# A change to a kernel

A Trainium2 kernel in raw Bass. Each change is traced through the code before it is run; then its result is given, and at the end why.

## The inputs

From the reference program:

~~~python
D_MODEL = 1024
BATCH = 1
SEQ = 512
DEPTH = 2
DEC_BATCH = 1
DEC_SEQ = 32
PAST_LEN = 256
CHUNK = 64
Q_BLOCK = 128
N_HEADS = 8
HEAD_DIM = 64
V_DIM = 2 * HEAD_DIM
ATTN_QK = N_HEADS * HEAD_DIM
ATTN_V = N_HEADS * V_DIM
D_LRU = D_MODEL
LRU_BLOCKS = 16
LRU_BW = D_LRU // LRU_BLOCKS
CONV_W = 4
LRU_C = 8.0
D_FF = 4 * D_MODEL
EPS = 1e-6
NEG = -1e30
IN_SIZES = (ATTN_QK, ATTN_QK, ATTN_QK, ATTN_QK, ATTN_V, D_LRU, D_LRU, D_MODEL, D_MODEL)
D_IN = 4 * ATTN_QK + ATTN_V + 2 * D_LRU + 2 * D_MODEL
kernel_name = "hybrid_diffattn_rglru_streaming_step"
_drawn_inputs = setup_inputs
def setup_inputs(seed: int = 0) -> dict:
    key = jax.random.key(seed)
    ks = jax.random.split(key, 32)
    f32 = jnp.float32
    nrm = lambda k, s, sc: jax.random.normal(k, s, f32) * sc
    gain = lambda k, s: 1.0 + 0.05 * jax.random.normal(k, s, f32)
    u = jax.random.uniform(ks[20], (DEPTH, D_LRU), f32, 0.9, 0.999)
    a_base = u ** (1.0 / LRU_C)
    lru_lambda = jnp.log(a_base) - jnp.log1p(-a_base)
    return {
        'x_prompt': nrm(ks[0], (BATCH, SEQ, D_MODEL), 1.0),
        'x_sample': nrm(ks[1], (DEC_BATCH, DEC_SEQ, D_MODEL), 1.0),
        'cache_k': nrm(ks[2], (DEPTH, DEC_BATCH, PAST_LEN, 2 * N_HEADS, HEAD_DIM), 1.0),
        'cache_v': nrm(ks[3], (DEPTH, DEC_BATCH, PAST_LEN, N_HEADS, V_DIM), 1.0),
        'state_conv': nrm(ks[4], (DEPTH, DEC_BATCH, CONV_W - 1, D_LRU), 1.0),
        'state_lru': nrm(ks[5], (DEPTH, DEC_BATCH, D_LRU), 0.5),
        'w_in': nrm(ks[6], (DEPTH, D_MODEL, D_IN), D_MODEL ** -0.5),
        'lambda_q1': nrm(ks[7], (DEPTH, HEAD_DIM), 0.1),
        'lambda_k1': nrm(ks[8], (DEPTH, HEAD_DIM), 0.1),
        'lambda_q2': nrm(ks[9], (DEPTH, HEAD_DIM), 0.1),
        'lambda_k2': nrm(ks[10], (DEPTH, HEAD_DIM), 0.1),
        'g_sub': gain(ks[11], (DEPTH, V_DIM)),
        'conv_w': nrm(ks[12], (DEPTH, CONV_W, D_LRU), CONV_W ** -0.5),
        'conv_b': nrm(ks[13], (DEPTH, D_LRU), 0.01),
        'w_rg': nrm(ks[14], (DEPTH, LRU_BLOCKS, LRU_BW, LRU_BW), LRU_BW ** -0.5),
        'b_rg': nrm(ks[15], (DEPTH, D_LRU), 0.01),
        'w_ig': nrm(ks[16], (DEPTH, LRU_BLOCKS, LRU_BW, LRU_BW), LRU_BW ** -0.5),
        'b_ig': nrm(ks[17], (DEPTH, D_LRU), 0.01),
        'lru_lambda': lru_lambda,
        'w_branch_attn': nrm(ks[18], (DEPTH, ATTN_V, D_MODEL), ATTN_V ** -0.5),
        'w_branch_lru': nrm(ks[19], (DEPTH, D_LRU, D_MODEL), D_LRU ** -0.5),
        'w_out': nrm(ks[21], (DEPTH, D_MODEL, D_MODEL), D_MODEL ** -0.5),
        'w_up': nrm(ks[22], (DEPTH, D_MODEL, D_FF), D_MODEL ** -0.5),
        'w_down': nrm(ks[23], (DEPTH, D_FF, D_MODEL), D_FF ** -0.5),
        'g_mix_pre': gain(ks[24], (DEPTH, D_MODEL)),
        'g_mix_post': gain(ks[25], (DEPTH, D_MODEL)),
        'g_mlp_pre': gain(ks[26], (DEPTH, D_MODEL)),
        'g_mlp_post': gain(ks[27], (DEPTH, D_MODEL)),
    }
def setup_inputs(seed=0):
    import zlib
    import numpy as np
    out = dict(_drawn_inputs(seed))
    spreads = {}
    factors = {'lambda_q2': 3.328, 'b_rg': 29.665, 'b_ig': 8.0}
    for name, (base, spread) in spreads.items():
        noise = np.random.default_rng([zlib.crc32(name.encode()), seed]).standard_normal(out[name].shape)
        drawn = base * np.exp(spread * noise) if base else spread * noise
        out[name] = __import__('jax').numpy.asarray(drawn.astype(out[name].dtype))
    for name, factor in factors.items():
        out[name] = (out[name] * factor).astype(out[name].dtype)
    return out
~~~

## The kernel

This version passes the check below. Parts that the changes do not touch are left out, as marked.

~~~python
import math
from contextlib import ExitStack
import concourse.bass as bass
from concourse import mybir
P = 128
ALU = mybir.AluOpType
ACT = mybir.ActivationFunctionType
F32 = mybir.dt.float32
F32R = mybir.dt.float32r
EPS = 1e-6
NHEAD = 8
HD = 64
VD = 128
# ... lines 14 to 16 left out
NS = 32
NP_ = 512
NT = NS + NP_
HT = NT // 2
PAST = 256
NKS = PAST + NS
# ... lines 23 to 28 left out
T_GB, T_WA, T_WL, T_WO, T_MLP = 48, 56, 64, 72, 80
(R_GPRE, R_GPOST, R_MPRE, R_MPOST, R_CW, R_CB, R_BR, R_BI, R_LAM, R_SC, R_SL) = (0, 1, 2, 3, 4, 8, 9, 10, 11, 12, 15)
NEG_DIST = 2.6e32
# ... lines 32 to 42 stand in the diff
    eng.wait_ge(sem, value)
class TileNo:
    def __init__(self, value, slot, hi=None, held=None, deep=False):
# ... lines 46 to 50 left out
def hybrid_encoder(nc, A, out):
    DEPTH = A["w_in"].shape[0]
    with ExitStack() as ctx:
        base = (nc.sbuf_base + 31) // 32 * 32
        arena = {}
        def at(name, shape, dt, offset):
            size = 4
            for s in shape[1:]:
                size *= s
            assert offset + size <= nc.sbuf_usable_end, (name, offset + size)
            arena[name] = (offset, size)
            return nc.alloc_sbuf_tensor_at(name, shape, dt, offset=offset)
# ... lines 63 to 73 left out
        def sem(name):
            return ctx.enter_context(nc.semaphore(name))
        TILE = NT * 4
# ... lines 77 to 81 left out
        S_AT = room(14592)
# ... lines 83 to 86 left out
        bias_s = sb("bias_s", [NS, 2, NKS])
# ... lines 88 to 107 left out
        BIG = room(4 * KT * TILE)
        O = at("O", [P, KT, NT], F32, BIG)
        o_lo = at("o_lo", [P, KT, NT], F32R, BIG)
        L = at("L", [P, KT, NT], F32, BIG + KT * TILE)
        l_lo = at("l_lo", [P, KT, NT], F32R, BIG + KT * TILE)
        GA = at("GA", [P, KT, NT], F32, BIG + 2 * KT * TILE)
        m_lo = at("m_lo", [P, KT, NT], F32R, BIG + 2 * KT * TILE)
# ... lines 115 to 119 left out
        V_AT = room(5 * 256 * 4 * 2 + 8192)
        v_hi = at("v_hi", [P, 5, 2, VD], F32R, V_AT)
        v_lo = at("v_lo", [P, 5, 2, VD], F32R, V_AT + 5120)
        pk_hi = at("pk_hi", [P, 2, PAST], F32R, V_AT + 10240)
        pk_lo = at("pk_lo", [P, 2, PAST], F32R, V_AT + 12288)
        pv_hi = at("pv_hi", [P, 2, 2 * VD], F32R, V_AT + 14336)
# ... lines 126 to 135 stand in the diff
        R_AT = room(7 * 552 * 4)
# ... lines 137 to 142 stand in the diff
        acc_y = at("acc_y", [P, NT], F32, R_AT + TILE)
        sq = at("sq", [P, 2, NT], F32, R_AT + 2 * TILE)
        rn = at("rn", [P, NT], F32, R_AT + 4 * TILE)
# ... lines 146 to 154 left out
        PX = ctx.enter_context(nc.psum_tensor("PX", [P, 4, 512], F32))
# ... lines 156 to 170 left out
        v_bank_done, v_hi_ready, v_lo_ready = sem("v_bank_done"), sem("v_hi_ready"), sem("v_lo_ready")
        stored = [sem("stored0"), sem("stored1")]
        v_stored = sem("v_stored")
        past_landed, past_turned, pk_hi_ready, pk_lo_ready, pv_hi_ready, pv_lo_ready = map(
            sem, ("past_landed", "past_turned", "pk_hi_ready", "pk_lo_ready", "pv_hi_ready", "pv_lo_ready"))
        bias_ready, scores_done, biased, max_ready, exp_done, norm_step, p_ready = map(
            sem, ("bias_ready", "scores_done", "biased", "max_ready", "exp_done", "norm_step", "p_ready"))
        p_turned, pt_hi_ready, pt_lo_ready, pv_done, o_placed = map(
            sem, ("p_turned", "pt_hi_ready", "pt_lo_ready", "pv_done", "o_placed"))
        o_squared, o_ssq, o_rs, o_normed, o_hi_ready, o_lo_ready = map(
            sem, ("o_squared", "o_ssq", "o_rs", "o_normed", "o_hi_ready", "o_lo_ready"))
        wg_zero, wg_landed, hist_ready, conv_first, conv_step, gates_done, lru_act, lru_step = map(
            sem, ("wg_zero", "wg_landed", "hist_ready", "conv_first", "conv_step", "gates_done", "lru_act", "lru_step"))
# ... lines 184 to 192 left out
        def out_bank(grp, half):
            if grp in (1, 2):
                return PX[:, 2, :] if (grp, half) == (1, 0) else PJ[:, 1, 0, :] if (grp, half) == (1, 1) else PX[:, 3 * half, :]
            if grp == 3:
                return PX[:, 1, :] if half == 0 else PJ[:, 1, 1, :]
# ... lines 198 to 210 left out
        def trio_bank(j, h):
            return PJ[:, j, h, 0:HW[h]] if j < 2 else PX[:, 2 + h, 0:HW[h]]
# ... lines 213 to 222 left out
        def cols(g):
            return slice(0, P) if g == 0 else slice(NS + P * (g - 1), NS + P * g)
        def q_shape(qi):
            qs = Q_ORDER[qi]
# ... lines 227 to 237 stand in the diff
        def turned_block(t, i, kt):
# ... lines 239 to 244 stand in the diff
            return GA[:, 2 * p:2 * p + 2, :].rearrange("p a b -> p (a b)")[:, 0:4 * 256].rearrange("p (g c) -> p g c", g=4)
        def v_sample_at(p):
            return L[0:NS, 2 * p + 1, 0:256]
# ... lines 248 to 261 left out
        def _(sp):
            sp.dma_start(x_in[0:NS, 0, :], A["x_sample"][0]).then_inc(x_landed, 16)
# ... lines 264 to 292 left out
            for g in range(5):
# ... lines 294 to 296 left out
                sp.dma_start(to, y_out[0:NS if g == 0 else P, g, :, :].rearrange("p a b -> p (a b)")).then_inc(out_stored, 16)
            sp.wait_ge(out_stored, 16 * 5)
        @block.gpsimd
        def _(pool):
# ... lines 301 to 338 left out
            def past_lo(g):
                pool.wait_ge(pv_hi_ready, g + 1)
                pool.tensor_tensor(pv_lo[:], pv_raw[:], pv_hi[:].bitcast(F32), ALU.subtract).then_inc(pv_lo_ready, 1)
            def store_k(l, p, m):
# ... lines 343 to 348 left out
                pool.dma_start(out["sample_k"][l, 0].rearrange("t h d -> t (h d)")[:, c:c + P], stage[0:NS, m, 0, :]).then_inc(stored[m], 16)
            def store_v(l, p):
# ... lines 351 to 353 left out
                pool.dma_start(out["prompt_v"][l, 0].rearrange("(g t) h d -> t g (h d)", t=P)[:, :, 256 * p:256 * p + 256],
                               v_rows_at(p)).then_inc(v_stored, 16)
                pool.wait_ge(evacuated, n + 6)
                own_wait(pool)
                pool.dma_start(out["sample_v"][l, 0].rearrange("t h d -> t (h d)")[:, 256 * p:256 * p + 256], v_sample_at(p)).then_inc(v_stored, 16)
            for l in range(DEPTH):
                for p in range(4):
# ... lines 361 to 365 left out
                    for i in range(4):
                        pool.wait_ge(qk_hi_ready, 4 * g + i + 1)
                        pool.tensor_tensor(qk_lo[:, i, :], T[:, i % 2, :], qk_hi[:, i, :].bitcast(F32), ALU.subtract).then_inc(qk_lo_ready, 1)
# ... lines 369 to 376 left out
                with pool.Fori(0, KT) as i:
                    pool.wait_ge(m_hi_ready, KT * l + i + 1)
                    own_wait(pool)
                    pool.tensor_tensor(m_lo[:, i, :], GB[:, i, :], m_hi[:, i, :].bitcast(F32), ALU.subtract).then_inc(m_lo_ready, 1)
                for c in range(2):
                    with pool.Fori(0, 4) as r:
                        for j in range(4):
# ... lines 384 to 386 left out
                            pool.tensor_tensor(u_lo[:, i, :], T[:, j % 2, :], u_hi[:, i, :].bitcast(F32), ALU.subtract).then_inc(u_lo_ready, 1)
            pool.wait_ge(stored[0], 32 * 4 * DEPTH)
            pool.wait_ge(stored[1], 32 * 4 * DEPTH)
            pool.wait_ge(v_stored, 32 * 4 * DEPTH)
# ... lines 391 to 398 left out
        def _(pe):
# ... lines 400 to 521 left out
            def v_groups(l, p, grps):
# ... lines 523 to 526 left out
                for grp in grps:
# ... lines 528 to 534 left out
                    for k in range(KT):
                        w = (his[:, :, k, :], los[:, :, k, :])
                        for a, b in ((0, 0), (0, 1), (1, 0)):
                            mm = pe.matmul(o, H[a][:, k, cols(grp)], w[b], start=k == 0 and a + b == 0, stop=k == KT - 1 and a == 1)
# ... lines 539 to 542 left out
            def scores(l, p, s):
                g = 4 * l + p
                sg, qs, m = 10 * g + s, Q_ORDER[s // 2], s % 2
# ... lines 546 to 549 left out
                need(pe, biased, 2 * sg, first=p + s == 0)
                QK = (qk_hi, qk_lo)
                PK = (pk_hi, pk_lo)
                R = (slice(0, HD), slice(HD, 2 * HD))
                if qs == 0:
                    for a, b in ((0, 0), (0, 1), (1, 0)):
                        for u in range(2):
                            pe.matmul(PX[:, u, 0:PAST], QK[a][R[u], m, 0:P], PK[b][R[u], m, :], start=a + b == 0, stop=a == 1)
                    for a, b in ((0, 0), (0, 1), (1, 0)):
                        for u in range(2):
                            mm = pe.matmul(PX[:, u, PAST:NKS], QK[a][R[u], m, 0:P], QK[b][R[u], 2 + m, 0:NS], start=a + b == 0, stop=a == 1)
                else:
                    kw = P * qs
                    for a, b in ((0, 0), (0, 1), (1, 0)):
                        for u in range(2):
                            mm = pe.matmul(PX[:, u, 0:kw], QK[a][R[u], m, cols(qs)], QK[b][R[u], 2 + m, NS:NS + kw], start=a + b == 0, stop=a == 1)
                mm.then_inc(scores_done, 1)
            def turn_p(l, p, t):
                g = 4 * l + p
                qi, heads = UNITS[t]
                qs = Q_ORDER[qi]
                pe.wait_ge(p_ready, 10 * g + 2 * qi + heads[-1] + 1)
                need(pe, pt_lo_ready, NU * g + t, first=p + t == 0)
                if t == 0 and p > 0:
                    pe.wait_ge(o_rs, 4 * g - 1)
                if qs == 0:
                    own_wait(pe)
                for i, u in enumerate(heads):
                    src = s1_at(qi, u)
                    for kt in range(3 if qs == 0 else qs):
                        o = turned_block(t, i, kt)
                        if qs > 0:
                            mm = pe.transpose(PX[:, 2, o], src[:, P * kt:P * kt + P], ident[:])
                        elif kt < 2:
                            mm = pe.transpose(PX[:, 2, o], src[:, P * kt:P * kt + P], ident[0:NS, 0:NS])
# ... lines 585 to 613 stand in the diff
                    n = mlp_tile(l, c, 4 * r, j)
                    gemm(n, H, 0, j % 2, n.value - 2 if isinstance(r, int) and j == 0 else n.value - 1)
            def down_four(l, c, r):
# ... lines 617 to 640 left out
            for k in range(KT):
                mm = pe.transpose(PX[:, 0, 32 * k:32 * k + 32], rows[0:32, P * k:P * k + P], ident[0:32, 0:32])
            mm.then_inc(par_turned, 1)
            pe.wait_ge(x_landed, 32)
            for k in range(KT):
                need(pe, x_new, k - 1)
                for grp in range(5):
                    if grp == 0:
                        o = PJ[:, k % 2, 0, 0:NS]
                    else:
                        o = PJ[:, k % 2, (grp - 1) // 2, (NS if grp < 3 else 0) + P * ((grp - 1) % 2):][:, 0:P]
                    if grp == 0:
                        mm = pe.transpose(o, x_in[0:NS, 0, P * k:P * k + P], ident[0:NS, 0:NS])
# ... lines 654 to 657 left out
            for l in range(DEPTH):
                N = TileNo(TL * l, 0)
                for p in range(4):
                    g = 4 * l + p
                    n, n1, n2, n3 = (pair_tile(l, p, i) for i in range(4))
                    if p == 0:
                        trio(2 * l, (n, n1, n2))
                        fourth(2 * l, n3)
                        pe.wait_ge(x_rs, 6 * l + 4)
                        for grp in range(5):
                            mm = pe.matmul(PX[:, 0, 2 * grp:2 * grp + 2], rs[:, cols(grp)], ident[:, 0:2], start=True, stop=True)
# ... lines 669 to 675 stand in the diff
                        gates(l, p - 1, 0)
                        gemm(n2, H, 0, 0, n.value + 1)
# ... lines 678 to 696 left out
                    for j in range(12):
                        i = pair_tile(l, p, 6 + j // 2)
                        gemm(i, H, 0, i.slot % 2, i.value - 1, ks=range(4 * (j % 2), 4 * (j % 2) + 4))
                        if j in WEIGH_AT:
                            weigh_v(l, p, WEIGH_AT[j])
                        if j < 10:
                            scores(l, p, j)
                        if j in TURN_AT:
                            turn_p(l, p, TURN_AT[j])
                g = 4 * l + 3
                for i in range(8):
# ... lines 708 to 715 stand in the diff
                        sub_ssq(l, 3, 0)
                    if i == 4:
# ... lines 718 to 721 left out
                for first, src, ready in ((T_WA, (o_hi, o_lo), o_lo_ready), (T_WL, (l_hi, l_lo), l_lo_ready)):
# ... lines 723 to 726 left out
                M = (m_hi, m_lo)
# ... lines 728 to 756 left out
            pe.wait_ge(lru_step, 12 * 8 * DEPTH)
            pe.transpose(PX[:, 3, 0:P], last[:].rearrange("p l r k -> p (l r k)"), ident[:]).then_inc(last_turned, 1)
# ... lines 759 to 771 left out
        def _(act):
            def split_hi(n, first=False):
                act.wait_ge(w_landed[n.slot], 4 * (n.value - n.slot) + 16)
                need(act, tile_done, n.held, first=first)
                act.activation(w_hi[:, n.hi, :, :], w_raw[:, n.slot, :, :], ACT.Copy).then_inc(w_hi_ready, 1)
            def load_table(func):
                act.activation(warm[:], eps_col[:], func)
            def h_chunk(S, h, c):
                l = S // 2
                act.wait_ge(x_new, CHUNKS[c][-1] + 1 if S == 0 else x_count(S) + 5 * h + c + 1)
                for k in CHUNKS[c]:
                    act.activation(h_hi[:, k, HC[h]], X[:, k, HC[h]], ACT.Copy, scale=gain(l, k, R_MPRE if S % 2 else R_GPRE)).then_inc(h_hi_ready, 1)
# ... lines 784 to 786 left out
            def half_log(dst, ssq, value, done, h):
                act.wait_ge(ssq, value)
                act.activation(dst[:, HC[h]], PX[:, h, 0:HW[h]], ACT.Ln, scale=1.0 / (KT * P), bias=eps_col[:, 0:1]).then_inc(done, 1)
# ... lines 790 to 807 left out
            def mix_out(l, i, h=None):
# ... lines 809 to 818 left out
                if h is None:
                    act.activation(halves(to), proj(n), ACT.Square, scale=0.5).then_inc(y_squared, 1)
                    act.activation(halves(Y[:, i, :]), proj(n), ACT.Copy, scale=gain(l, i, R_GPOST)).then_inc(evacuated, 1)
                else:
                    o = trio_bank(n.slot % 2, h)
                    act.activation(to[:, HC[h]], o, ACT.Square, scale=0.5).then_inc(y_squared, 1)
                    act.activation(Y[:, i, HC[h]], o, ACT.Copy, scale=gain(l, i, R_GPOST)).then_inc(half_evacuated if h == 0 else evacuated, 1)
            def f_square(l, m, h=None):
                t = m if h is None else m + h
                act.wait_ge(f_scaled, 9 * l + t + 1)
                c = slice(0, NT) if h is None else HC[h]
                if t == 0:
                    need(act, y_ssq, 4 * l + 2)
# ... lines 832 to 835 left out
                act.activation(Y[:, m, c], Y[:, m, c], ACT.Copy, scale=gain(l, m, R_MPOST)).then_inc(f_gained, 1)
# ... lines 837 to 864 left out
            def qk_split(l, p, i):
                g = 4 * l + p
                act.wait_ge(evacuated, TL * l + 12 * p + i + 1)
                act.activation(qk_hi[:, i, :], T[:, i % 2, :], ACT.Copy).then_inc(qk_hi_ready, 1)
            def stage_k(l, p, m):
                g = 4 * l + p
# ... lines 871 to 877 stand in the diff
                n = TL * l + 12 * p
                act.wait_ge(evacuated, n + 5)
                act.activation(v_hi[:, 1:5, :, :].rearrange("p g u c -> p g (u c)"), v_rows_at(p), ACT.Copy).then_inc(v_hi_ready, 1)
                act.wait_ge(evacuated, n + 6)
                act.activation(v_hi[0:NS, 0, :, :].rearrange("p u c -> p (u c)"), v_sample_at(p), ACT.Copy).then_inc(v_hi_ready, 1)
            def past_split(l, p):
                g = 4 * l + p
                act.wait_ge(past_turned, g + 1)
                act.activation(pk_hi[:], PX[:, 2, :].rearrange("p (m c) -> p m c", m=2), ACT.Copy).then_inc(pk_hi_ready, 1)
                act.activation(pv_hi[:], pv_raw[:], ACT.Copy).then_inc(pv_hi_ready, 1)
            def exponents(l, p, s):
                qi, m = s // 2, s % 2
                nr, b = q_shape(qi)[0], qi % 2
                act.wait_ge(max_ready, 10 * (4 * l + p) + s + 1)
                for u in range(2):
                    buf = s1_at(qi, u) if m == 0 else s2_at(qi, u)
# ... lines 894 to 911 stand in the diff
                act.activation(L[:, 2 * p + u, :], T[:, u, :], ACT.Gelu_apprx_tanh).then_inc(gelu_done, 1)
            def gate_a(l, p, u):
                act.wait_ge(evacuated, TL * l + 12 * p + 10 + u + 1)
                act.activation(GA[:, 2 * p + u, :], T[:, u, :], ACT.Tanh, scale=0.5).then_inc(ga_done, 1)
            def conv_start(l, p, u):
# ... lines 917 to 919 left out
                need(act, lru_step, 12 * g2 if u == 0 else 12 * g2 - 9, first=p + u == 0)
                act.activation(uc[:], U[:, u, 0:LW], ACT.Identity, scale=gain(l, f, R_CW), bias=gain(l, f, R_CB)).then_inc(conv_first, 1)
            def gate_acts(l, p, u):
# ... lines 923 to 925 left out
                need(act, lru_step, 12 * g2, first=p + u == 0)
                need(act, pv_lo_ready, 4 * l + p + 2 if p < 3 else 0)
                for j, t in enumerate((tr, ti)):
                    act.activation(t[:].rearrange("p (a b) -> p a b", a=2), PX[:, 2 * j:2 * j + 2, 0:LH], ACT.Tanh, scale=0.5,
# ... lines 930 to 934 left out
            def lru_root(l, p, u):
                g2 = 2 * (4 * l + p) + u
                act.wait_ge(lru_step, 12 * g2 + 2)
# ... lines 938 to 944 stand in the diff
                g2 = 2 * (4 * l + p) + u
                act.wait_ge(o_ssq, g2 + 1)
                need(act, o_normed, g2, first=p + u == 0)
                act.activation(halves(rr(p)), PX[:, 2:4, 0:HT], ACT.Ln, scale=1.0 / VD, bias=eps_col[:, 0:1]).then_inc(o_rs, 1)
# ... lines 949 to 952 left out
            def up_four(l, c, r):
                first = isinstance(r, int) and c == 0
                for j in range(4):
# ... lines 956 to 963 left out
                    act.activation(u_hi[:, i, :], T[:, j % 2, :], ACT.Copy).then_inc(u_hi_ready, 1)
# ... lines 965 to 994 left out
            for k in range(KT):
                act.wait_ge(x_turned, k + 1)
                c = NS + 2 * P
                act.activation(X[:, k, 0:c], PJ[:, k % 2, 0, 0:c], ACT.Copy)
                act.activation(X[:, k, c:NT], PJ[:, k % 2, 1, 0:2 * P], ACT.Copy).then_inc(x_new, 1)
# ... lines 1000 to 1009 left out
            for l in range(DEPTH):
                N = TileNo(TL * l, 0)
                for p in range(4):
                    for i in range(5):
# ... lines 1014 to 1026 left out
                            sub_exp(l, p - 1, 0)
                        if i < 4:
                            qk_split(l, p, i)
# ... lines 1030 to 1036 stand in the diff
                        if i == 3 and p > 0:
                            sub_square(l, p - 1, 1)
                        if i == 4:
# ... lines 1040 to 1049 left out
                    for j in range(12):
                        if j % 2 == 0:
                            split_hi(pair_tile(l, p, 7 + j // 2))
                        if j in WEIGH_AT:
                            place_o(l, p, WEIGH_AT[j])
                        if j in TURN_AT:
                            p_split(l, p, TURN_AT[j])
# ... lines 1057 to 1066 left out
                for i in range(8):
# ... lines 1068 to 1076 left out
                    if i == 3:
                        sub_log(l, 3, 0)
                        sub_exp(l, 3, 0)
# ... lines 1080 to 1086 stand in the diff
                        sub_square(l, 3, 1)
                    if i == 6:
                        sub_log(l, 3, 1)
                        sub_exp(l, 3, 1)
                    for f in o_turns[i]:
                        act.wait_ge(o_normed, 8 * l + f + 1)
                        act.activation(o_hi[:, f, :], O[:, f, :], ACT.Copy).then_inc(o_hi_ready, 1)
                with act.Fori(0, KT // 4) as r:
                    for j in range(4):
# ... lines 1096 to 1099 left out
                        act.wait_ge(lru_step, 12 * (8 * l + i + 1))
                        own_wait(act)
                        act.activation(l_hi[:, i, :], L[:, i, :], ACT.Copy).then_inc(l_hi_ready, 1)
                with act.Fori(0, KT // 4) as r:
                    for j in range(4):
# ... lines 1105 to 1108 left out
                        act.activation(m_hi[:, i, :], GB[:, i, :], ACT.Copy).then_inc(m_hi_ready, 1)
# ... lines 1110 to 1122 left out
                for c in range(2):
# ... lines 1124 to 1126 left out
                    if c == 0:
                        act.wait_ge(x_ssq, 3 * l + 3)
                        act.activation(halves(r2q[:]), PX[:, 0:2, 0:HT], ACT.Ln, scale=1.0 / (KT * P), bias=eps_col[:, 0:1]).then_inc(x_rs, 1)
# ... lines 1130 to 1145 left out
            act.activation(last_t[:], PX[:, 3, 0:P], ACT.Copy).then_inc(last_placed, 1)
            for grp in range(5):
                nr = NS if grp == 0 else P
                for half in range(2 if grp < 3 else 1):
                    act.wait_ge(out_turned, 2 * grp + half + 1)
                    act.activation(y_out[0:nr, grp, half, :], out_bank(grp, half)[0:nr, :], ACT.Copy).then_inc(out_placed, 1)
        @block.vector
        def _(dve):
            def split_lo(n):
                dve.wait_ge(w_hi_ready, n.value + 1)
                dve.tensor_tensor(w_lo[:, n.slot, :, :], w_raw[:, n.slot, :, :], w_hi[:, n.hi, :, :].bitcast(F32), ALU.subtract).then_inc(w_lo_ready, 1)
            def h_rest(S, h, c):
                l = S // 2
                for k in CHUNKS[c]:
                    dve.wait_ge(h_hi_ready, 16 * S + 8 * h + k + 1)
                    dve.scalar_tensor_tensor(out=h_lo[:, k, HC[h]], in0=X[:, k, HC[h]], scalar=gain(l, k, R_MPRE if S % 2 else R_GPRE),
                                             in1=h_hi[:, k, HC[h]].bitcast(F32), op0=ALU.mult, op1=ALU.subtract).then_inc(h_lo_ready, 1)
# ... lines 1163 to 1266 left out
            def v_rows(l, p, bank):
# ... lines 1268 to 1273 left out
                else:
                    dve.wait_ge(tile_done, TL * l + 12 * p + 6)
                    i = dve.tensor_scalar(v_sample_at(p), PJ[0:NS, 1, 0, 0:256], rs_tok[0:NS, 0:1], None, ALU.mult)
                if bank > 0:
                    i.then_inc(evacuated, 1)
            def v_split_lo(l, p):
                g = 4 * l + p
                dve.wait_ge(v_hi_ready, 2 * g + 1)
                dve.tensor_tensor(v_lo[:, 1:5, :, :].rearrange("p g u c -> p g (u c)"), v_rows_at(p),
                                  v_hi[:, 1:5, :, :].rearrange("p g u c -> p g (u c)").bitcast(F32), ALU.subtract).then_inc(v_lo_ready, 1)
                dve.wait_ge(v_hi_ready, 2 * g + 2)
                dve.tensor_tensor(v_lo[0:NS, 0, :, :].rearrange("p u c -> p (u c)"), v_sample_at(p),
                                  v_hi[0:NS, 0, :, :].rearrange("p u c -> p (u c)").bitcast(F32), ALU.subtract).then_inc(v_lo_ready, 1)
            def u_tile(l, p, u):
# ... lines 1288 to 1294 left out
                dve.tensor_tensor(U[:, u, 3:3 + NS], PJ[:, n.slot % 2, 0, 0:NS], rs[:, 0:NS], ALU.mult)
                dve.tensor_tensor(U[:, u, 38:38 + HT - NS], PJ[:, n.slot % 2, 0, NS:HT], rs[:, NS:HT], ALU.mult)
                dve.tensor_tensor(U[:, u, 38 + HT - NS:38 + NP_], PJ[:, n.slot % 2, 1, 0:HT], rs[:, HT:NT], ALU.mult).then_inc(evacuated, 1)
# ... lines 1298 to 1316 left out
            def bias_max(l, p, s):
                g = 4 * l + p
                sg, qi, m = 10 * g + s, s // 2, s % 2
                nr, w = q_shape(qi)
                b = qi % 2
                if s == 0:
                    dve.wait_ge(bias_ready, 2 * g + 2)
                    dve.wait_ge(stored[0], 32 * (g + 1))
# ... lines 1325 to 1338 stand in the diff
                                             accum_out=mx[0:nr, b, 2 * m + u:2 * m + u + 1]).then_inc(biased, 1)
                dve.wait_ge(biased, 2 * sg + 2)
                dve.tensor_scalar(neg_mx[0:nr, b, 2 * m:2 * m + 2], mx[0:nr, b, 2 * m:2 * m + 2], -SCALE, None, ALU.mult).then_inc(max_ready, 1)
            def combine(l, p, qi):
                g = 4 * l + p
                nr, b = q_shape(qi)[0], qi % 2
                n = 4 * (5 * g + qi)
                dve.wait_ge(exp_done, n + 4)
                dve.reciprocal(rl[0:nr, b, :], lsum[0:nr, b, :]).then_inc(norm_step, 1)
                dve.wait_ge(norm_step, n + 1)
                dve.tensor_scalar(rl2[0:nr, b, :], rl[0:nr, b, 2:4], neg_lam[0:nr, l:l + 1], None, ALU.mult).then_inc(norm_step, 1)
                for u in range(2):
                    dve.tensor_scalar(s1_at(qi, u), s1_at(qi, u), rl[0:nr, b, u:u + 1], None, ALU.mult).then_inc(norm_step, 1)
                for u in range(2):
                    dve.wait_ge(norm_step, n + 3 + u)
# ... lines 1354 to 1363 stand in the diff
            def conv(l, p, u):
                g2, f = 2 * (4 * l + p) + u, 2 * p + u
# ... lines 1366 to 1371 left out
            def lru_a(l, p, u):
                g2 = 2 * (4 * l + p) + u
                need(dve, lru_step, 12 * g2, first=p + u == 0)
                dve.wait_ge(lru_act, 5 * g2 + 3)
                dve.tensor_tensor(tm[:], aa[:], aa[:], ALU.mult).then_inc(lru_step, 1)
                dve.wait_ge(lru_act, 5 * g2 + 4)
                dve.wait_ge(lru_step, 12 * g2 + 1)
                dve.scalar_tensor_tensor(out=tm[:], in0=tm[:], scalar=1.0, in1=tr[:], op0=ALU.add, op1=ALU.mult).then_inc(lru_step, 1)
                dve.scalar_tensor_tensor(out=ti[:], in0=ti[:], scalar=1.0, in1=uc[:], op0=ALU.add, op1=ALU.mult).then_inc(lru_step, 1)
            def lru_b(l, p, u):
                g2, f = 2 * (4 * l + p) + u, 2 * p + u
                dve.wait_ge(lru_act, 5 * g2 + 5)
                dve.wait_ge(lru_step, 12 * g2 + 3)
                dve.scalar_tensor_tensor(out=ti[:], in0=ti[:], scalar=0.5, in1=tm[:], op0=ALU.mult, op1=ALU.mult).then_inc(lru_step, 1)
                dve.wait_ge(lru_step, 12 * g2 + 4)
                dve.tensor_tensor_scan(tm[:, 0:NS], aa[:, 0:NS], ti[:, 0:NS], gain(l, f, R_SL), ALU.mult, ALU.add).then_inc(lru_step, 1)
                dve.tensor_tensor_scan(tm[:, PR:PR + NP_], aa[:, PR:PR + NP_], ti[:, PR:PR + NP_], 0.0, ALU.mult, ALU.add).then_inc(lru_step, 1)
                dve.wait_ge(gelu_done, g2 + 1)
                dve.wait_ge(lru_step, 12 * g2 + 6)
                dve.tensor_tensor(L[:, f, 0:NS], L[:, f, 0:NS], tm[:, 0:NS], ALU.mult).then_inc(lru_step, 1)
                dve.tensor_tensor(L[:, f, NS:NT], L[:, f, NS:NT], tm[:, PR:PR + NP_], ALU.mult).then_inc(lru_step, 1)
                dve.tensor_copy(last[:, l, 0:3, f], U[:, u, 547:550]).then_inc(lru_step, 1)
                dve.tensor_copy(last[:, l, 3:6, f], U[:, u, NS:NS + 3]).then_inc(lru_step, 1)
                dve.tensor_copy(last[:, l, 6:7, f], tm[:, PR + NP_ - 1:PR + NP_]).then_inc(lru_step, 1)
                dve.tensor_copy(last[:, l, 7:8, f], tm[:, NS - 1:NS]).then_inc(lru_step, 1)
            def sub_norm(l, p, u):
# ... lines 1398 to 1400 left out
                dve.scalar_tensor_tensor(out=O[:, f, :], in0=O[:, f, :], scalar=gs[:, l:l + 1], in1=rr(p), op0=ALU.mult, op1=ALU.mult).then_inc(o_normed, 1)
# ... lines 1402 to 1481 left out
            dve.tensor_copy(par[:], PX[:, 0, 0:256].rearrange("p (k r) -> p k r", r=32)).then_inc(par_step, 1)
# ... lines 1483 to 1526 left out
            for l in range(DEPTH):
                N = TileNo(TL * l, 0)
                for p in range(4):
                    for i in range(5):
# ... lines 1531 to 1544 left out
                        if i == 3 and p == 0:
                            dve.wait_ge(rs_turned, l + 1)
                            dve.tensor_copy(rs_tok[:], PX[:, 0, 0:10].rearrange("p (g c) -> p g c", c=2)[:, :, 0]).then_inc(rs_tok_ready, 1)
# ... lines 1548 to 1586 left out
                for i in range(8):
# ... lines 1588 to 1605 left out
                    for f in o_turns[i]:
                        dve.wait_ge(o_hi_ready, 8 * l + f + 1)
                        dve.tensor_tensor(o_lo[:, f, :], O[:, f, :], o_hi[:, f, :].bitcast(F32), ALU.subtract).then_inc(o_lo_ready, 1)
                with dve.Fori(0, KT // 4) as r:
                    for j in range(4):
# ... lines 1611 to 1613 left out
                        dve.tensor_tensor(l_lo[:, i, :], L[:, i, :], l_hi[:, i, :].bitcast(F32), ALU.subtract).then_inc(l_lo_ready, 1)
# ... lines 1615 to 1690 left out
~~~

## The check

Each version is built for the chip and then run in the instruction-level simulator with its race detector on. The run must end, and the outputs must be finite and agree with the reference within bounds. A version can fail by a data race, a semaphore race, a deadlock, NaN or inf, wrong values, a read of memory that it has not written, or a refusal by the build. The simulator fills memory that was never written with NaN and refuses most reads of bytes that still belong to an earlier tile.

## Change 1, to the kernel above

~~~diff
--- before.py
+++ after.py
@@ -32,11 +32,12 @@
 HW = (288, 256)
 HC = (slice(0, 288), slice(288, 544))
 CHUNKS = ((0,), (1,), (2, 3), (4, 5), (6, 7))
-Q_ORDER = (4, 1, 3, 0, 2)
-UNITS = ((0, (0,)), (0, (1,)), (1, (0, 1)), (2, (0,)), (2, (1,)), (3, (0, 1)), (4, (0, 1)))
-TURN_AT = {3: 0, 4: 1, 5: 2, 7: 3, 8: 4, 9: 5, 11: 6}
-WEIGH_AT = {j + 1: t for j, t in TURN_AT.items()}
-NU = len(UNITS)
+Q_ORDER = (3, 4, 1, 2, 0)
+UNITS = ((0, (0,)), (0, (1,)), (1, (0,)), (1, (1,)), (2, (0, 1)), (3, (0, 1)), (4, (0, 1)))
+TURN_AT = {3: 0, 4: 1, 5: 2, 6: 3, 7: 4, 9: 5, 11: 6}
+WEIGH_AT = {6: 0, 7: 1, 10: 2, 12: 3}
+TURNED_BY = (3, 4, 6, 7)
+NU, NW = 7, 4
 def need(eng, sem, value, first=False):
     if first or isinstance(value, int) and value <= 0:
         return
@@ -126,10 +127,9 @@
         pv_lo = at("pv_lo", [P, 2, 2 * VD], F32R, V_AT + 16384)
         o_hi = at("o_hi", [P, KT, NT], F32R, V_AT)
         Y = at("Y", [P, KT, NT], F32, V_AT)
-        pt_hi = at("pt_hi", [P, 4 * P], F32R, S_AT)
-        pt_lo = at("pt_lo", [P, 4 * P], F32R, S_AT + 2048)
-        s1 = at("s1", [P, 1600], F32, S_AT + 4096)
-        s2 = at("s2", [P, 2, 512], F32, S_AT + 10496)
+        s1 = at("s1", [P, 1792], F32, S_AT)
+        s2 = at("s2", [P, 1024], F32, S_AT + 7168)
+        pt_lo = at("pt_lo", [P, 1024], F32R, S_AT + 10496)
         stage = at("stage", [P, 2, 5, P], F32, S_AT + 4096)
         sq_o = at("sq_o", [P, NT], F32, S_AT + 9216)
         rr_end = at("rr_end", [P, NT], F32, S_AT + 9216 + TILE)
@@ -137,6 +137,7 @@
         U = at("U", [P, 2, 552], F32, R_AT)
         o_ = R_AT + 2 * 552 * 4
         uc, tr, aa, ti, tm = (at(n, [P, LW], F32, o_ + i * 552 * 4) for i, n in enumerate(["uc", "tr", "aa", "ti", "tm"]))
+        pt_hi = at("pt_hi", [P, 1024], F32R, o_ + 552 * 4)
         pk_raw = at("pk_raw", [P, 2, 2, P], F32, o_ + 3 * 552 * 4)
         pv_raw = at("pv_raw", [P, 2, 2 * VD], F32, o_ + 4 * 552 * 4)
         acc_x = at("acc_x", [P, NT], F32, R_AT)
@@ -227,11 +228,11 @@
             return (NS, NKS) if qs == 0 else (P, P * qs)
         def s1_at(qi, u):
             nr, w = q_shape(qi)
-            o = (512 * u, 1024 + P * u, 384 * u, 1024 + NKS * u, 768 * u)[qi]
+            o = (384 * u, 768 + 512 * u, P * u, 256 + 256 * u, 768 + NKS * u)[qi]
             return s1[0:nr, o:o + w]
         def s2_at(qi, u):
             nr, w = q_shape(qi)
-            return s2[0:nr, u, 0:w]
+            return s2[0:nr, w * u:w * u + w]
         def turned_width(t):
             qi, heads = UNITS[t]
             return len(heads) * (3 * NS if Q_ORDER[qi] == 0 else P * Q_ORDER[qi])
@@ -239,6 +240,29 @@
             qs = Q_ORDER[UNITS[t][0]]
             w, n = (NS, 3) if qs == 0 else (P, qs)
             return slice(w * (n * i + kt), w * (n * i + kt) + w)
+        def wide_pt(p, u, lo):
+            if u == 1:
+                flat = (pt_lo if lo else pt_hi)[:]
+            else:
+                flat = (l_lo if lo else m_lo)[:, 2 * p:2 * p + 2, :].rearrange("p a b -> p (a b)")[:, 0:1024]
+            return flat.rearrange("p (k c) -> p k c", k=4)
+        def narrow_pt(lo):
+            return (pt_lo if lo else pt_hi)[:, 0:768].rearrange("p (u c) -> p u c", u=2)
+        def sample_pt(lo):
+            return (pt_lo if lo else pt_hi)[:, 768:768 + 6 * NS]
+        def pt_part(p, t, lo):
+            qi, heads = UNITS[t]
+            qs = Q_ORDER[qi]
+            if qs == 0:
+                return sample_pt(lo)
+            if qs < 3:
+                return narrow_pt(lo)[:, :, 0:P] if qs == 1 else narrow_pt(lo)[:, :, P:3 * P]
+            return wide_pt(p, heads[0], lo)[:, 0:qs, P * (qs - 3):P * (qs - 2)]
+        def turned_part(t):
+            qi, heads = UNITS[t]
+            qs = Q_ORDER[qi]
+            flat = PX[:, 2, 0:turned_width(t)]
+            return flat if qs == 0 else flat.rearrange("p (k c) -> p k c", k=2 if qs < 3 else qs)
         def rr(p):
             return rr_end[:] if p == 3 else L[:, 2 * p + 2, :]
         def v_rows_at(p):
@@ -585,29 +609,36 @@
                         else:
                             mm = pe.transpose(PX[0:NS, 2, o], src[:, PAST:NKS], ident[0:NS, 0:NS])
                 mm.then_inc(p_turned, 1)
-            def weigh_v(l, p, t):
-                g = 4 * l + p
-                qi, heads = UNITS[t]
-                qs = Q_ORDER[qi]
-                if t == 0:
+            def weigh_v(l, p, v):
+                g = 4 * l + p
+                if v == 0:
                     pe.wait_ge(v_lo_ready, 2 * g + 2)
                     pe.wait_ge(pv_lo_ready, g + 1)
-                pe.wait_ge(pt_lo_ready, NU * g + t + 1)
-                need(pe, o_placed, NU * g + t, first=p + t == 0)
-                V, PV, PT = (v_hi, v_lo), (pv_hi, pv_lo), (pt_hi, pt_lo)
-                kts = range(3) if qs == 0 else range(qs)
-                w = NS if qs == 0 else P
-                for i, u in enumerate(heads):
-                    for kt in kts:
-                        o = turned_block(t, i, kt)
-                        for a, b in ((0, 0), (0, 1), (1, 0)):
-                            if qs > 0:
-                                v, pt = V[a][:, 1 + kt, u, :], PT[b][:, o]
-                            elif kt < 2:
-                                v, pt = PV[a][:, kt, VD * u:VD * u + VD], PT[b][:, o]
-                            else:
-                                v, pt = V[a][0:NS, 0, u, :], PT[b][0:NS, o]
-                            mm = pe.matmul(PX[:, 3, w * i:w * i + w], v, pt, start=kt == 0 and a + b == 0, stop=kt == kts[-1] and a == 1)
+                pe.wait_ge(pt_lo_ready, NU * g + TURNED_BY[v])
+                need(pe, o_placed, NW * g + v, first=p + v == 0)
+                V, PV = (v_hi, v_lo), (pv_hi, pv_lo)
+                passes = ((0, 0), (0, 1), (1, 0))
+                if v < 2:
+                    for kt in range(4):
+                        c = slice(0, 2 * P) if kt < 3 else slice(P, 2 * P)
+                        for a, b in passes:
+                            mm = pe.matmul(PX[:, 3, c], V[a][:, 1 + kt, v, :], wide_pt(p, v, b)[:, kt, c], start=kt + a + b == 0, stop=kt == 3 and a == 1)
+                elif v == 2:
+                    for u in range(2):
+                        for kt in range(2):
+                            for a, b in passes:
+                                mm = pe.matmul(PX[:, 3, 2 * P * u + P * kt:2 * P * u + 2 * P], V[a][:, 1 + kt, u, :],
+                                               narrow_pt(b)[:, u, (0, 2 * P)[kt]:(2 * P, 3 * P)[kt]], start=kt + a + b == 0, stop=kt == 1 and a == 1)
+                else:
+                    for u in range(2):
+                        for kt in range(3):
+                            o = turned_block(6, u, kt)
+                            for a, b in passes:
+                                if kt < 2:
+                                    w, pt = PV[a][:, kt, VD * u:VD * u + VD], sample_pt(b)[:, o]
+                                else:
+                                    w, pt = V[a][0:NS, 0, u, :], sample_pt(b)[0:NS, o]
+                                mm = pe.matmul(PX[:, 3, NS * u:NS * u + NS], w, pt, start=kt + a + b == 0, stop=kt == 2 and a == 1)
                 mm.then_inc(pv_done, 1)
             def up_four(l, c, r):
                 for j in range(4):
@@ -669,7 +700,7 @@
                         mm.then_inc(rs_turned, 1)
                     else:
                         gemm(n, H, 0, 0, n.value - 1)
-                        weigh_v(l, p - 1, NU - 1)
+                        weigh_v(l, p - 1, NW - 1)
                         turn_past(l, p)
                         gemm(n1, H, 0, 1, n.value)
                         pe.wait_ge(pk_lo_ready, g + 1)
@@ -708,8 +739,8 @@
                     n = N + (T_GB + i)
                     gemm(n, H, 0, n.slot % 2, n.value - 1)
                     if i == 0:
-                        weigh_v(l, 3, NU - 1)
-                        pe.wait_ge(o_placed, NU * (g + 1))
+                        weigh_v(l, 3, NW - 1)
+                        pe.wait_ge(o_placed, NW * (g + 1))
                     if i == 1:
                         gates(l, 3, 0)
                     if i == 2:
@@ -871,7 +902,7 @@
                 act.wait_ge(k_turned, 2 * g + m + 1)
                 need(act, stored[m], 32 * g, first=p == 0)
                 if m == 0:
-                    need(act, pv_done, NU * g, first=p == 0)
+                    need(act, pv_done, NW * g, first=p == 0)
                 act.activation(stage[0:NS, m, 0, :], PX[0:NS, 1, 0:P], ACT.Copy)
                 act.activation(stage[:, m, 1:5, :], PX[:, 0, :].rearrange("p (g c) -> p g c", c=P), ACT.Copy).then_inc(k_staged, 1)
             def v_split(l, p):
@@ -894,18 +925,24 @@
                     act.activation(buf, buf, ACT.Exp, bias=neg_mx[0:nr, b, 2 * m + u:2 * m + u + 1], scale=SCALE,
                                    accum_out=lsum[0:nr, b, 2 * m + u:2 * m + u + 1]).then_inc(exp_done, 1)
             def p_split(l, p, t):
-                n = NU * (4 * l + p) + t
-                act.wait_ge(p_turned, n + 1)
-                need(act, pv_done, n, first=p + t == 0)
-                w = turned_width(t)
-                act.activation(pt_hi[:, 0:w], PX[:, 2, 0:w], ACT.Copy).then_inc(pt_hi_ready, 1)
-            def place_o(l, p, t):
-                qi, heads = UNITS[t]
-                act.wait_ge(pv_done, NU * (4 * l + p) + t + 1)
-                c = cols(Q_ORDER[qi]) if Q_ORDER[qi] else slice(0, NS)
-                w = c.stop - c.start
-                act.activation(O[:, 2 * p + heads[0]:2 * p + heads[-1] + 1, c],
-                               PX[:, 3, 0:w * len(heads)].rearrange("p (u c) -> p u c", u=len(heads)), ACT.Copy).then_inc(o_placed, 1)
+                g = 4 * l + p
+                act.wait_ge(p_turned, NU * g + t + 1)
+                if t == 0:
+                    act.wait_ge(v_stored, 32 * (g + 1))
+                    act.wait_ge(v_lo_ready, 2 * g + 2)
+                    need(act, pv_done, NW * g, first=p == 0)
+                    need(act, lru_step, 24 * g)
+                if t == 4:
+                    act.wait_ge(pv_done, NW * g + 2)
+                act.activation(pt_part(p, t, 0), turned_part(t), ACT.Copy).then_inc(pt_hi_ready, 1)
+            def place_o(l, p, v):
+                act.wait_ge(pv_done, NW * (4 * l + p) + v + 1)
+                if v < 2:
+                    act.activation(O[:, 2 * p + v, cols(3).start:cols(4).stop], PX[:, 3, 0:2 * P], ACT.Copy).then_inc(o_placed, 1)
+                else:
+                    c = slice(cols(1).start, cols(2).stop) if v == 2 else slice(0, NS)
+                    act.activation(O[:, 2 * p:2 * p + 2, c], PX[:, 3, 0:2 * (c.stop - c.start)].rearrange("p (u c) -> p u c", u=2),
+                                   ACT.Copy).then_inc(o_placed, 1)
             def gelu(l, p, u):
                 act.wait_ge(evacuated, TL * l + 12 * p + 8 + u + 1)
                 act.wait_ge(v_stored, 32 * (4 * l + p + 1))
@@ -938,7 +975,7 @@
                 act.activation(tm[:], tm[:], ACT.Sqrt, scale=-1.0).then_inc(lru_act, 1)
             def sub_square(l, p, u):
                 g2 = 2 * (4 * l + p) + u
-                act.wait_ge(o_placed, NU * (4 * l + p + 1))
+                act.wait_ge(o_placed, NW * (4 * l + p + 1))
                 need(act, o_ssq, g2, first=p + u == 0)
                 act.activation(sq_o[:], O[:, 2 * p + u, :], ACT.Square).then_inc(o_squared, 1)
             def sub_log(l, p, u):
@@ -1030,7 +1067,7 @@
                         if i == 3 and p == 0:
                             stage_k(l, p, 0)
                         if i == 0 and p > 0:
-                            place_o(l, p - 1, NU - 1)
+                            place_o(l, p - 1, NW - 1)
                             past_split(l, p)
                             sub_square(l, p - 1, 0)
                             load_table(ACT.Exp)
@@ -1080,7 +1117,7 @@
                     act.wait_ge(evacuated, n.value + 1)
                     act.activation(GB[:, i, :], T[:, i % 2, :], ACT.Tanh, scale=0.5).then_inc(gb_done, 1)
                     if i == 0:
-                        place_o(l, 3, NU - 1)
+                        place_o(l, 3, NW - 1)
                         sub_square(l, 3, 0)
                         load_table(ACT.Exp)
                     if i == 4:
@@ -1325,14 +1362,13 @@
                     dve.wait_ge(stored[1], 32 * (g + 1))
                     need(dve, o_ssq, 2 * g, first=p == 0)
                     need(dve, p_turned, NU * g, first=p == 0)
-                if m == 0 and qi in (3, 4):
-                    dve.wait_ge(p_turned, NU * g + qi)
+                    need(dve, pv_done, NW * g, first=p == 0)
+                if m == 0 and qi > 1:
+                    dve.wait_ge(p_turned, NU * g + (1, 2, 4)[qi - 2])
                 need(dve, p_ready, 10 * g + 2 * qi - 2 * (1 - m), first=p == 0 and s < 3)
                 dve.wait_ge(scores_done, sg + 1)
                 own_wait(dve)
                 for u in range(2):
-                    if (qi, m) == (2, 0):
-                        dve.wait_ge(p_turned, NU * g + u + 1)
                     dve.tensor_tensor_reduce(out=s1_at(qi, u) if m == 0 else s2_at(qi, u), in0=PX[0:nr, u, 0:w],
                                              in1=bias_s[:, u, :] if nr == NS else bias_p[:, u, NP_ - w:NP_],
                                              scale=1.0, scalar=-3.0e38, op0=ALU.add, op1=ALU.max,
@@ -1354,10 +1390,10 @@
                     dve.scalar_tensor_tensor(out=s1_at(qi, u), in0=s2_at(qi, u), scalar=rl2[0:nr, b, u:u + 1], in1=s1_at(qi, u),
                                              op0=ALU.mult, op1=ALU.add).then_inc(p_ready, 1)
             def p_split(l, p, t):
-                n = NU * (4 * l + p) + t
-                w = turned_width(t)
-                dve.wait_ge(pt_hi_ready, n + 1)
-                dve.tensor_tensor(pt_lo[:, 0:w], PX[:, 2, 0:w], pt_hi[:, 0:w].bitcast(F32), ALU.subtract).then_inc(pt_lo_ready, 1)
+                if t == 1:
+                    dve.wait_ge(p_ready, 10 * (4 * l + p) + 4)
+                dve.wait_ge(pt_hi_ready, NU * (4 * l + p) + t + 1)
+                dve.tensor_tensor(pt_part(p, t, 1), turned_part(t), pt_part(p, t, 0).bitcast(F32), ALU.subtract).then_inc(pt_lo_ready, 1)
             def past_lo(l, p):
                 dve.wait_ge(pk_hi_ready, 4 * l + p + 1)
                 dve.tensor_tensor(pk_lo[:], PX[:, 2, :].rearrange("p (m c) -> p m c", m=2), pk_hi[:].bitcast(F32), ALU.subtract).then_inc(pk_lo_ready, 1)
~~~

### Trace

1. The diff, hunk by hunk:
   - `Q_ORDER`, `UNITS`, `TURN_AT` and `WEIGH_AT` are reordered. `TURNED_BY` and `NW = 4` are new.
   - `s1`, `s2` and `pt_lo` are laid out again in the `S_AT` room. `pt_hi` moves to `o_ + 2208`.
   - `s1_at` and `s2_at` get new offsets. `wide_pt`, `narrow_pt`, `sample_pt`, `pt_part` and `turned_part` are new.
   - `weigh_v` makes four weighings into PX bank 3. Counts of `pv_done` and `o_placed` become `NW` per pair.
   - `p_split` on ACT and DVE, `place_o` and the waits in `bias_max` change.

2. Bytes in `S_AT`. `s1` takes 0..7168, `s2` 7168..11264 and `pt_lo` 10496..14592, which ends exactly at the room's 14592. Elements 832..1023 of `s2` lie on `pt_lo` elements 0..191. Only qi=1 (w=512, u=1, elements 512..1023) reaches there: qi=0 ends at 768, qi=2 at 256, qi=3 at 512, qi=4 at 576. Can `pt_lo` be written before that `s2` is consumed? Its first write is t=1, and DVE waits there for `p_ready >= 10g+4`, both increments of `combine(1)`. In the next pair, `need(dve, pv_done, NW * g)` at s=0 covers PE's reads of `pt_lo`. Both directions are ordered.

3. That wait is DVE waiting on its own increments, so `combine(1)` must stand earlier on DVE than `p_split(1)` at j=4. `bias_max` at s=5 needs `p_ready` 10g+4, so `combine(1)` stands before `bias_max(5)`, either at the end of j=4 or the start of j=5. The deciding lines are in 1548 to 1586, left out. If it stood at j=5, DVE would hang. The printed lines show no such order.

4. `s1` reuse. qi0 has 0..768, qi1 768..1792, qi2 0..256, qi3 256..768, qi4 768..1344.
   - qi2 overwrites qi0's u=0 block and needs t=0 turned: count 1.
   - qi3 overlaps both qi0 blocks: count 2.
   - qi4 overlaps qi1 u=0 and, at 1280..1344, u=1: t=2 and t=3, count 4.
   
   The tuple `(1, 2, 4)` gives exactly these. PE turns t=0 at j=3, t=1 at j=4 and t=3 at j=6, before s=4, 6 and 8 respectively need them, so no cycle comes from these waits. The removed per-u wait for (2,0) is covered by count 1.

5. Indexing of the wide parts. qs=3 fills `[:, 0:3, 0:128]` and qs=4 fills `[:, 0:4, 128:256]`. `weigh_v` reads columns 0:256 for kt 0..2 and 128:256 for kt=3, so the unwritten `[3, 0:128]` is never read. `TURNED_BY[0]=3` covers t=0 and t=2; `TURNED_BY[1]=4` covers t=1 and t=3. The output is 256 wide, as is `cols(3).start:cols(4).stop` = 288:544.

6. Narrow parts. qs=1 gives width 256 as [2,128] into 0:128 of each u; qs=2 gives 512 as [2,256] into 128:384. kt=0 uses 0:256 (q-block 1 kt 0, q-block 2 kt 0), and kt=1 uses 256:384 into output 128:256. That is correct. Sample blocks are `32*(3u+kt)`, six of them, and count 7 covers t=6.

7. Accumulation flags. Does the start of u=1 in bank 3 destroy u=0? As the Trainium skill's PSUM page states, `first_mm` clears bits over the bank, not data, and u=0's chain is finished by then. In the v<2 chain the last matmul covers only half the columns with stop; the same page says `last_mm` has no observable effect. The sums stand.

8. `pt_hi` at `R_AT+6624..10720` covers `tr` and `aa`, but not `uc`, `pk_raw` or `pv_raw`. Earlier users of `tr` and `aa` are the previous pair's LRU, closed by `need(act, lru_step, 24 * g)` at t=0. `sq` and `rn` also overlap. The normalisation of x feeds `rs`, `rs_tok` and the v rows, whose `v_stored` and `v_lo_ready` are awaited at t=0. Later `gate_acts(l, p, u)` follows `place_o(l, p, 3)` on ACT for pairs below 3, from the printed i=0 position. For pair 3, `gates(l,3,0)` follows the last weighing too.

9. Head 0 uses `m_lo` (on GA) and `l_lo` (on L) blocks 2p and 2p+1. These hold `v_rows_at(p)` and `v_sample_at(p)`. The DMAs from them are closed by `v_stored >= 32(g+1)`, and both ACT's own reads and DVE's by `v_lo_ready >= 2g+2`. DVE writes `l_lo` only after `pt_hi_ready`, which follows those waits.

10. Who overwrites these next? `gate_a` waits for tile 10's evacuation. Tile 10 is computed at j=8,9 and PE completes in program order, so weighing 0 at j=6 is done. `gelu(0)` waits for tile 8, computed at j=4,5, which is earlier than weighing 0. Could it overwrite `l_lo` block 2p? Only if ACT calls it before `place_o(0)` at j=6, which waits on `pv_done`. The call is in lines 1057 to 1066, left out; the sole printed line for it does not order it. With Exp in use until s=9, a Gelu call inside the loop would switch tables, so a late call is more plausible.

11. `rr(p-1)` is L block 2p, also under `l_lo`. ACT's sub-exponent precedes the pair's j loop as far as printed, and DVE's `sub_norm` read is on the same engine as the overwrite. Its place is left out.

12. Reuse of `pt_hi`/`pt_lo` inside a pair. t=4 overwrites wide head 1; ACT waits `pv_done >= 4g+2`, and PE issues weighing 1 at j=7 before turning t=4 at j=7. On ACT `place_o(1)` also comes before. The sample part 768:960 is disjoint from narrow 0:768. `sq_o`, which touches `pt_lo`, waits `o_placed >= 4(g+1)`. For p > 0 `stage` waits `pv_done >= 4g`, which implies all `s1` turns are complete.

13. Operand legality. New matmul operands are F32R SBUF views, DVE subtraction has one PSUM input, and ACT and DVE reads of bank 2 are serialised by `pt_hi_ready`. The t=6 copy reads full partitions over stale data from t=5, which is written.

14. Weighing up. No printed line fails. The riskiest new access is head 0's parts in `l_lo` and `m_lo`, closed before use by `v_stored` and `v_lo_ready`. What stays open is the left-out placement of `combine(1)` (a hang) and of `gelu` (a race). The forecast is that it passes.

Verdict before the run: it passes the check (chance of passing: 71 in 100).

### Result

The version passed the check. It also gave the right result on a Trainium2 chip.

## Why change 1 passed

A near version failed with a data race:

~~~text
RaceCondition: Single-core race (core 0)
WRITE(pt_lo_97) without proper synchronization with prior op READ(s2_96) which is DVE instruction #145, but this WRITE is only synchronized with DVE instructions through #143.
[cut]
~~~

From that version to this one:

~~~diff
--- before.py
+++ after.py
@@ -1391,4 +1391,6 @@
                                              op0=ALU.mult, op1=ALU.add).then_inc(p_ready, 1)
             def p_split(l, p, t):
+                if t == 1:
+                    dve.wait_ge(p_ready, 10 * (4 * l + p) + 4)
                 dve.wait_ge(pt_hi_ready, NU * (4 * l + p) + t + 1)
                 dve.tensor_tensor(pt_part(p, t, 1), turned_part(t), pt_part(p, t, 0).bitcast(F32), ALU.subtract).then_inc(pt_lo_ready, 1)
~~~

The easiest place to break is the new overlap in the score room. `s2` takes bytes 7168 to 11264 and `pt_lo` starts at 10496, so 768 bytes are shared: `s2` elements 832 to 1023 and `pt_lo` elements 0 to 191. Only query block index 1 (width 512), head 1, reaches that part of `s2`. `combine` reads it as `in0=s2_at(qi, u)`, and unit 1 is the first in the pair to write `pt_lo`.

Both instructions run on DVE, and program order did not satisfy the checker. The near version differs only by lacking `dve.wait_ge(p_ready, 10 * (4 * l + p) + 4)` at `t == 1`. Its message names WRITE(pt_lo_97) after READ(s2_96), DVE instruction #145, ordered only through #143. #145 is likely the head 1 read in `combine` for index 1. Two `p_ready` increments per index make 10g+4 the completion of exactly that `combine`.

The rule comes from the message: a DVE write over bytes that an earlier DVE instruction read through another tensor needs a wait that covers that read's completion, or an explicit drain. For the next pair, `need(dve, pv_done, NW * g, first=p == 0)` holds `s2` writes behind PE's reads of `pt_lo`.

The trace in hindsight. Step 2 decided it, with the right bytes, elements and count. Step 10 is false in "the sole printed line for it does not order it": `gelu` prints two waits, on `evacuated` and `v_stored`; neither orders it after weighing 0. Step 11 leans on "on the same engine as the overwrite", yet the message reports a DVE read and a later DVE write as a race, so engine identity closes nothing there. Steps 3, 8, 10 and 11 rested partly on left-out lines, step 10 also on a guess about table switches. The pass settles the hang doubted in step 3, and for the checker the `gelu` and `rr` doubts. Step 14 named a different access as riskiest than the one the near version broke.

To carry over. When buffers are laid out again so that one engine's output overlaps its own earlier input, compute the shared elements, find the last instruction that reads them, and check for a wait that covers that instruction's completion, or an explicit drain, before the first write, even on the same DVE queue.
